# A change to a kernel

A Trainium2 kernel in raw Bass. Each change is traced through the code before it is run; then its result is given, and at the end why.

## The inputs

From the reference program:

~~~python
D_MODEL = 1024
BATCH = 1
SEQ = 256
DEPTH = 2
GRID_W = 64
CTX_LEN = 256
N_MOD = 9
SC_WIDTH = 512
SC_KSIZE = 3
ML_HEADS = 4
ML_DQK = 128
ML_DV = 256
ML_CHUNK = 64
ML_QK_W = ML_HEADS * ML_DQK
ML_V_W = ML_HEADS * ML_DV
DA_HEADS = 4
DA_HALF = 64
DA_DV = 2 * DA_HALF
DA_QK_W = DA_HEADS * 2 * DA_HALF
DA_V_W = DA_HEADS * DA_DV
Q_BLOCK = 128
ROPE_BASE = 10000.0
FFN_HIDDEN = 2816
ALPHA = (2 * DEPTH) ** 0.25
BETA = (8 * DEPTH) ** -0.25
LN_EPS = 1e-5
kernel_name = 'hybrid_conv_mlstm_diffattn_prefix_block'
_drawn_inputs = setup_inputs
def setup_inputs(seed: int = 0) -> dict:
    key = jax.random.key(seed)
    ks = iter(jax.random.split(key, 32))
    def nrm(shape, s):
        return jax.random.normal(next(ks), shape, jnp.float32) * s
    n_in = sum(mixer_split_sizes())
    f_off = 3 * SC_WIDTH + 2 * ML_QK_W + 2 * ML_V_W + 2 * ML_HEADS
    forget_bias = jnp.tile(jnp.linspace(3.0, 6.0, ML_HEADS, dtype=jnp.float32), 2)
    return {
        'x': nrm((BATCH, SEQ, D_MODEL), 1.0),
        'c': nrm((BATCH, D_MODEL), 1.0),
        'ctx': nrm((BATCH, CTX_LEN, D_MODEL), 1.0),
        'c_ctx': nrm((D_MODEL,), 1.0),
        'w_ada': nrm((DEPTH, D_MODEL, N_MOD * D_MODEL), 0.5 * D_MODEL ** -0.5),
        'b_ada': nrm((DEPTH, N_MOD * D_MODEL), 0.02),
        'ln_g': 1.0 + nrm((DEPTH, 3, D_MODEL), 0.02),
        'ln_b': nrm((DEPTH, 3, D_MODEL), 0.02),
        'ffn1_up': nrm((DEPTH, D_MODEL, 2 * FFN_HIDDEN), D_MODEL ** -0.5),
        'ffn1_down': nrm((DEPTH, FFN_HIDDEN, D_MODEL), BETA * FFN_HIDDEN ** -0.5),
        'ffn2_up': nrm((DEPTH, D_MODEL, 2 * FFN_HIDDEN), D_MODEL ** -0.5),
        'ffn2_down': nrm((DEPTH, FFN_HIDDEN, D_MODEL), BETA * FFN_HIDDEN ** -0.5),
        'w_in': nrm((DEPTH, D_MODEL, n_in), D_MODEL ** -0.5),
        'b_in': nrm((DEPTH, n_in), 0.02).at[:, f_off:f_off + 2 * ML_HEADS].add(forget_bias),
        'conv_w': nrm((DEPTH, SC_KSIZE, SC_WIDTH), SC_KSIZE ** -0.5),
        'w_sc': nrm((DEPTH, SC_WIDTH, D_MODEL), BETA * SC_WIDTH ** -0.5),
        'w_ml': nrm((DEPTH, ML_V_W, D_MODEL), BETA * ML_V_W ** -0.5),
        'w_da': nrm((DEPTH, DA_V_W, D_MODEL), BETA * DA_V_W ** -0.5),
        'w_o': nrm((DEPTH, D_MODEL, D_MODEL), BETA * D_MODEL ** -0.5),
        'lam_q1': nrm((DEPTH, DA_HALF), 0.1),
        'lam_k1': nrm((DEPTH, DA_HALF), 0.1),
        'lam_q2': nrm((DEPTH, DA_HALF), 0.1),
        'lam_k2': nrm((DEPTH, DA_HALF), 0.1),
        'da_norm_g': 1.0 + nrm((DEPTH, DA_DV), 0.02),
    }
def setup_inputs(seed=0):
    import zlib
    import numpy as np
    out = dict(_drawn_inputs(seed))
    spreads = {}
    factors = {'lam_q1': 3.371, 'lam_k1': 8.0, 'lam_q2': 8.0, 'lam_k2': 8.0, 'da_norm_g': 45.346}
    for name, (base, spread) in spreads.items():
        noise = np.random.default_rng([zlib.crc32(name.encode()), seed]).standard_normal(out[name].shape)
        drawn = base * np.exp(spread * noise) if base else spread * noise
        out[name] = jnp.asarray(drawn.astype(out[name].dtype))
    for name, factor in factors.items():
        out[name] = (out[name] * factor).astype(out[name].dtype)
    return out
~~~

## The kernel

This version passes the check below. Parts that the changes do not touch are left out, as marked.

~~~python
import math
import numpy as np
import concourse.bass as bass
from concourse import mybir
F32 = mybir.dt.float32
F32R = mybir.dt.float32r
ACT = mybir.ActivationFunctionType
ALU = mybir.AluOpType
AXX = mybir.AxisListType.X
P = 128
D = 1024
KD = D // P
SEG = 256
TOK = 2 * SEG
TT = TOK // P
DEPTH = 2
FH = 2816
KF = FH // P
N_IN = 9232
MG_COL = 4608
GRID_W = 64
HEADS = 4
# ... lines 23 to 28 left out
DOWN_K = [range(0, 6), range(6, 12), range(12, 17), range(17, 22)]
LAST_K = [range(0, 6), range(6, 12), range(12, 18), range(18, 22)]
# ... lines 31 to 37 stand in the diff
SEC = {"sb": 0, "cg": 4, "sx": 8, "mq": 12, "mk": 16, "mv": 20, "mo": 28,
       "dq": 36, "dk": 40, "dv": 44, "gs": 48, "gm": 56, "gd": 64}
ADA_OF = {(0, "up0"): 4, (0, "down0"): 13, (0, "up1"): 16, (1, "up0"): 25, (1, "down0"): 34}
UP_BODIES, DOWN_BODIES = KF // 2, KD // 2
# ... lines 42 to 48 left out
LAG = (0, 0, 2, 4)
# ... lines 50 to 53 left out
EARLY_SPLITS = sum(i < 8 for i in STAGE_SPLITS)
# ... lines 55 to 82 left out
def before(n, count, first=1):
# ... lines 84 to 98 left out
def u_count(n, order, k):
    if n == 0:
        return FIRST_ITEMS.index((order, ITEM_OF[k])) + 1
    return items_before(n, 0) + len(ITEM) * order + ITEM_OF[k] + 1
def xn_count(n, order, k):
    return items_before(n, 1) + len(ITEM) * order + ITEM_OF[k] + 1
def in_col(tile):
    return tile * P + (16 if tile >= 36 else 0)
def bias_at(layer, tile):
# ... lines 108 to 120 stand in the diff
    fill = [("dq", 0), ("sx", 2), ("sb", 2), ("cg", 3), ("dk", 0),
            ("dq", 1), ("sx", 3), ("sb", 3), ("dk", 1), ("mo", 0),
            ("dq", 2), ("mo", 1), ("mo", 2), ("mo", 3), ("dk", 2),
            ("dq", 3), ("mo", 4), ("mo", 5), ("dk", 3), ("mo", 6)]
    for h in range(HEADS):
        order += [("ml_v", h)] * (h == 0) + [("ml_s", h, s) for s in range(TT)] + [("ml_p", h)] + fill[0:2]
        order += [("ml_n", h, 0), ("ml_n", h, 1)] + fill[2:3] + [("qk_high", h + 1)] * (h + 1 < HEADS)
# ... lines 128 to 136 left out
def evacuation_order(order, layer, vector):
    order = [step for step in order if layer < DEPTH - 1 or step[0] not in ("ml_v", "ml_p")]
    for h in range(HEADS):
        if layer == DEPTH - 1:
            s3 = order.index(("ml_s", h, 3))
            order[s3], order[s3 + 1] = order[s3 + 1], order[s3]
        elif vector:
            n0 = order.index(("ml_n", h, 0))
            order[n0 - 1:n0 + 2] = order[n0:n0 + 2] + order[n0 - 1:n0]
    return order
ORDERS = [proj_order(layer) for layer in range(DEPTH)]
# ... lines 148 to 154 stand in the diff
    for step in order:
        if step[0] in EVAC_ENGINE:
# ... lines 157 to 163 left out
def attention_units(layer):
    tiles = range(2 if layer == DEPTH - 1 else 0, TT)
# ... lines 166 to 171 left out
        first = 4 * (head - 1)
# ... lines 173 to 186 left out
    order = []
# ... lines 188 to 217 left out
GATE_CHUNKS = [[step for step in order if step[0] in GATE_KN] for order in GATE_ORDERS]
assert [len(a) for a in GATE_CHUNKS] == [6 * KD] * DEPTH
def gate_nth(step):
    return {"gs": 0, "sc": 0, "gm": KD, "ml": KD, "gd": 2 * KD, "da": 2 * KD}[step[0]] + step[1]
PLANS, PROJ_R, PROJ_A, PROJ_D = zip(*(proj_plan(order) for order in ORDERS))
# ... lines 223 to 233 stand in the diff
    out, r, a, d = {}, 0, 4, 4
    for layer in range(DEPTH):
        for name in ("up0", "down0", "proj", "gate", "wo", "up1", "down1"):
            out[layer, name] = (r, a, d)
            kind = name.rstrip("01")
            r += {"up": CH_UP, "down": CH_DOWN, "proj": PROJ_R[layer], "gate": 6 * KD, "wo": CH_WO}[kind]
            a += {"up": KF, "down": 0, "proj": PROJ_A[layer], "gate": 3 * KD, "wo": 0}[kind]
# ... lines 241 to 243 left out
BASES, CHUNKS = bases()
# ... lines 245 to 247 left out
LATE = BASES[DEPTH - 1, "gate"][0]
assert LATE % RAW == 0
FIRST_SLOT = {2: RAW_LATE, 3: RAW_LATE + 1}
def raw_place(base, c, i=0, step=0):
    r = base + c
    if isinstance(i, int) and r + step * i in FIRST_SLOT:
        return FIRST_SLOT[r + step * i], 16, 0
    if r < LATE:
        late = 1 if isinstance(i, int) and r + step * i < RAW else 0
        room = r - 2 * RAW + 1 if isinstance(i, int) and r + step * i < 3 * RAW else r - RAW + 1
        return r % RAW, 16 * (r // RAW + late) + 16 * step // RAW * i, room + step * i
    slot = (r - LATE) % RAW_LATE
    before = LATE // RAW - 1 if slot < RAW else 0
    return (slot, 16 * (before + (r - LATE) // RAW_LATE + 1) + 16 * step // RAW_LATE * i,
            r - RAW_LATE + 1 + step * i)
# ... lines 263 to 274 left out
def build(nc, x, c, ctx, c_ctx, w_ada, b_ada, ln_g, ln_b, ffn1_up, ffn1_down, ffn2_up, ffn2_down,
# ... lines 276 to 278 left out
    def at(name, shape, dtype, offset=None):
        size = int(np.prod(shape[1:])) * 4
        if offset is None:
            offset = spot[0]
            spot[0] += (size + 31) // 32 * 32
        return nc.alloc_sbuf_tensor_at(name, shape, dtype, offset=offset)
# ... lines 285 to 291 left out
    value_bias = below("value_bias", [P, 3 * BLOCK], F32)
# ... lines 293 to 295 left out
    u_hi = at("u_hi", [P, KD, TOK], F32R)
    u_lo = at("u_lo", [P, KD, TOK], F32R)
    raw = at("raw", [P, RAW, D], F32)
    w_hi = at("w_hi", [P, SPLIT, D], F32R)
    w_lo = at("w_lo", [P, SPLIT, D], F32R)
    con = at("con", [P, 1032], F32)
    ident, mask_f, mask_b = con[:, 0:128], con[:, 128:256], con[:, 256:384]
# ... lines 303 to 315 left out
    gate = at("gate", [P, KD, 2], F32)
    neg_lam = at("neg_lam", [P, DEPTH], F32)
# ... lines 318 to 324 stand in the diff
    region = spot[0] = (spot[0] + P - 1) // (2 * P) * (2 * P) + P
    spot[0] += 96 * 1024
    scr = [at(f"scr{i}", [P, TOK], F32) for i in range(6)]
    assert spot[0] <= 229368, spot[0]
    KB = 1024
    ada_in_up = at("ada_in_up", [P, 2, 2 * BLOCK], F32, region + 88 * KB)
    ada_in_down = at("ada_in_down", [P, 2, 2 * BLOCK], F32, region + 96 * KB)
# ... lines 332 to 354 left out
    vaug = at("vaug", [P, TT, HEADS, 258], F32, region + 16 * KB)
# ... lines 356 to 393 left out
    dqk = at("dqk", [P, 8, TOK], F32, region + 80 * KB)
# ... lines 395 to 402 stand in the diff
        return 12 * layer + i + (4 if kind == "mo" else 0)
    def raw_tiles(slot, kt_n=KD):
        if slot < RAW:
            return raw[:, slot, :].rearrange("p (k n) -> p k n", n=P)[:, 0:kt_n, :]
        if slot >= RAW_LATE:
            return ada_in_up[:, slot - RAW_LATE, :].rearrange("p (k n) -> p k n", n=P)[:, 0:kt_n, :]
        return h[:, 0:kt_n, (slot - RAW) * P:(slot - RAW + 1) * P]
    def is_apart(r):
        return isinstance(r, int) and r in APART
# ... lines 412 to 419 stand in the diff
            hi, lo = apart_hi[:, :, :], apart_lo[:, :, :]
        else:
            own, seg = apart_rows(r)
            hi, lo = u_hi[:, own, seg], u_lo[:, own, seg]
            raw_view = raw[:, raw_slot, 0:kn * P].rearrange("p (k n) -> p k n", n=2 * P)
        return hi, lo, raw_view
    def first_half(a, second=False):
        return a[:, KD // 2:KD, :] if second else a[:, 0:KD // 2, :]
    def stage_parts(n):
        hi, lo = (stage_hi, stage_lo) if n < EARLY_SPLITS else (late_hi, late_lo)
        nth = n if n < EARLY_SPLITS else n - EARLY_SPLITS
        return hi[:, nth % 4, :], lo[:, nth % 4, :]
    def weight_tiles(r, slot, k):
        own = slice(k * P, (k + 1) * P)
# ... lines 434 to 438 left out
        own = slice(seg.start + k % 2 * P, seg.start + (k % 2 + 1) * P)
# ... lines 440 to 442 left out
    def split_room(r):
        if is_apart(r):
            return last_chunks(APART[r][0]) + 4 - 4 * KD
        if is_apart(r - SPLIT):
            return r - 2 * SPLIT + 1
        return r - SPLIT + 1
    ps = [nc.alloc_psum_tensor(f"ps{i}", [P, 512], F32) for i in range(8)]
    mean_of, spread_of = (ps[6], ps[4]), (ps[7], ps[5])
    LAST_DOWN = (4, 5)
# ... lines 452 to 459 stand in the diff
    cs_split, stage_hi_done, stage_lo_done, stage_used = (
        sem(n) for n in ("cs_split", "stage_hi_done", "stage_lo_done", "stage_used"))
    zeroed = sem("zeroed")
    rows_turned, cols_ready, cs_ready, lam_dot, lam_exp = (
        sem(n) for n in ("rows_turned", "cols_ready", "cs_ready", "lam_dot", "lam_exp"))
    x_turned, hi_done, lo_done, chunk_used, evac_act, evac_dve = (
        sem(n) for n in ("x_turned", "hi_done", "lo_done", "chunk_used", "evac_act", "evac_dve"))
    ada_copied, ada_done, ada_ev, g_hi_done, g_ready, sum_done = (
        sem(n) for n in ("ada_copied", "ada_done", "ada_ev", "g_hi_done", "g_ready", "sum_done"))
    ada_in = [sem(f"ada_in{i}") for i in range(2)]
    ada_mul, ada_turned, ada_totalled = (sem(n) for n in ("ada_mul", "ada_turned", "ada_totalled"))
    acc_stored, fold_landed, fold_half, fold_done = (
        sem(n) for n in ("acc_stored", "fold_landed", "fold_half", "fold_done"))
    ln_pivot, ln_pivot_out, ln_cent, ln_sq, ln_added, ln_rest = (
        sem(n) for n in ("ln_pivot", "ln_pivot_out", "ln_cent", "ln_sq", "ln_added", "ln_rest"))
    ln_cols, ln_mean, ln_var, ln_std, ln_inverse, ln_spread, ln_xn, half_done = (
        sem(n) for n in ("ln_cols", "ln_mean", "ln_var", "ln_std", "ln_inverse", "ln_spread", "ln_xn", "half_done"))
    u_first_done, u_whole_done = sem("u_first_done"), sem("u_whole_done")
    first_in = [sem(f"first_in{q}") for q in range(4)]
    first_hi, first_lo, first_mod = (sem(n) for n in ("first_hi", "first_lo", "first_mod"))
# ... lines 480 to 487 stand in the diff
    q_high, q_ready, k_high, k_ready = (sem(n) for n in ("q_high", "q_ready", "k_high", "k_ready"))
    ng_ready, s_ready, e_ready, pw_ready = (sem(n) for n in ("ng_ready", "s_ready", "e_ready", "pw_ready"))
    num_ready, hsum_ready, h_turned, ht_ready = (sem(n) for n in ("num_ready", "hsum_ready", "h_turned", "ht_ready"))
    sc_ready, smax_ready, p_ready, wgt_ready, wgt_turned, wt_ready, o_ready, o_copied, o_sq = (
        sem(n) for n in ("sc_ready", "smax_ready", "p_ready", "wgt_ready", "wgt_turned", "wt_ready",
                         "o_ready", "o_copied", "o_sq"))
    o_std, o_scaled, o_turned, yda_f, yda_h, yda_ready = (
        sem(n) for n in ("o_std", "o_scaled", "o_turned", "yda_f", "yda_h", "yda_ready"))
    ada_summed = sem("ada_summed")
    z_part, z_sum, z_hi_done, z_ready = (sem(n) for n in ("z_part", "z_sum", "z_hi_done", "z_ready"))
    gate_abs = sem("gate_abs")
# ... lines 499 to 505 stand in the diff
    dve_chain = sem("dve_chain")
    act_chain = sem("act_chain")
# ... lines 508 to 513 left out
    def t0_of(layer, x_only=True):
# ... lines 515 to 518 left out
        layer, i = (n - 1) // 3, (n - 1) % 3
# ... lines 520 to 528 left out
        layer, i = (n - 1) // 3, (n - 1) % 3
# ... lines 530 to 539 left out
    def query_tiles(layer, head, t=None):
# ... lines 541 to 577 left out
        kind, i = NTH_PROJ[n]
        _, _, a, d = PLANS[layer][kind, i]
        _, a0, d0 = BASES[layer, "proj"]
        return (evac_act, a0 + a + 1) if EVAC_ENGINE[kind] == "act" else (evac_dve, d0 + d + 1)
    def gate_temp(step):
        kind, k = step
# ... lines 584 to 587 left out
        step = GATE_CHUNKS[layer][n - 4]
        _, a0, d0 = BASES[layer, "gate"]
# ... lines 590 to 594 left out
    for layer in range(DEPTH):
# ... lines 596 to 603 left out
    def _(sp):
# ... lines 605 to 633 left out
        def load(place, src, kt_n):
            slot, _, split_before = place
# ... lines 636 to 652 left out
        def up(layer, f):
            base = BASES[layer, f"up{f}"][0]
            src = ups[f][layer].rearrange("(k p) n -> p k n", p=P)
            block = ADA_OF.get((layer, f"up{f}"))
            begin = ADA_BEGIN.get((layer, f"up{f}"))
            def body(i):
                has = block is not None and (not isinstance(i, int) or begin <= i < begin + ADA_UP)
                if has:
                    ada_layer = (block - begin + (i if isinstance(i, int) else PEELED)) // ADA_BLOCKS
                    nth = i - begin + (block - ADA_BLOCKS * ada_layer)
# ... lines 663 to 665 left out
                for q in range(4):
# ... lines 667 to 676 left out
                    if begin == 2 and isinstance(i, int) and i == 1 and q >= RAW:
                        sp.wait_ge(chunk_used, base)
# ... lines 679 to 686 left out
            if layer == DEPTH - 1 and f:
                sp.wait_ge(chunk_used, base)
                for dst, src_row in ((gain_row, ln_g), (shift_row, ln_b)):
                    sp.dma_start(dst[:, :], src_row[layer, 2].partition_broadcast(P)).then_inc(rows_landed, 16)
            if base == 0:
# ... lines 692 to 699 stand in the diff
                body(i)
            body(UP_BODIES - 1)
        def down(layer, f):
            base = BASES[layer, f"down{f}"][0]
            src = downs[f][layer].rearrange("(k p) n -> p k n", p=P)
            block = ADA_OF.get((layer, f"down{f}"))
            pending = ADA_OF[layer, f"up{f}"] + ADA_UP - 1 if ADA_BEGIN.get((layer, f"up{f}")) == 2 else None
            def body(i):
                ada = block is not None and isinstance(i, int) and i < ADA_DOWN[layer]
                for q in range(8):
                    ks = (LAST_K if is_apart(base + 8 * i + q) else DOWN_K)[q % 4]
                    load(raw_place(base, q, i, 8), columns(src[:, ks[0]:ks[-1] + 1, :], q // 4 * P, 2 * i * P), len(ks))
                    if ada and q >= 4:
                        if q == 4:
                            sp.wait_ge(g_ready, KF * (2 * layer + f + 1))
# ... lines 715 to 717 left out
                    if i and block is not None and i <= ADA_DOWN[layer] and q in (2, 3):
# ... lines 719 to 721 left out
        def mixer(layer):
            base = BASES[layer, "proj"][0]
            src = w_in[layer].rearrange("(k p) n -> p k n", p=P)
# ... lines 725 to 734 stand in the diff
                    load(raw_place(r, 0), src[:, :, col:col + P], KD)
                if step == ("mq", 3):
# ... lines 737 to 744 stand in the diff
            if base == LATE:
                sp.wait_ge(lo_done, LATE)
                sp.wait_ge(h_ready, KD * 5)
            for n, (kind, k) in enumerate(GATE_CHUNKS[layer]):
                if kind in SIGMOIDS:
                    col = in_col(SEC[kind] + k)
# ... lines 751 to 761 left out
        for layer in range(DEPTH):
# ... lines 763 to 773 left out
    def _(pe):
# ... lines 775 to 795 left out
        def slab(i, es=range(2)):
# ... lines 797 to 803 left out
            for e in es:
# ... lines 805 to 808 left out
                else:
                    hi, lo = stage_parts(n)
# ... lines 811 to 832 left out
        def chunk(r, slot, bank, parts, cols_of, first=True, last=True, ready=None, signal=chunk_used,
                  after_k=None, then=None):
# ... lines 835 to 1017 left out
        def down(layer, f):
# ... lines 1019 to 1027 left out
            def part(q, i, cols_of, signal=chunk_used, bank=None, after_k=None, then=None):
# ... lines 1029 to 1076 left out
        def proj(layer, step):
            r, n, _, _ = PLANS[layer][step]
            base, a0, d0 = BASES[layer, "proj"]
            t = slice(t0_of(layer, step[0] in X_ONLY), TOK)
            if n >= 4:
                earlier = [m for m in range(n) if PROJ_BANK[m] == PROJ_BANK[n]]
                pe.wait_ge(*proj_done(layer, earlier[-1]))
                if n > BESIDE_ML[-1]:
                    pe.wait_ge(hsum_ready, nth_out(layer, HEADS - 1, TT - 1) + 1)
                chunk(base + r, (base + r) % SPLIT, PROJ_BANK[n], of(u_hi, u_lo, range(KD), t), t)
            elif n == 3:
                interleaved(base, 3 * layer + 1)
            if n == 3 + len(X_FIRST):
                pe.wait_ge(u_ready, u_count(3 * layer + 1, 1, KD - 1))
        def values(layer, step):
# ... lines 1092 to 1098 stand in the diff
            for t in range(TT):
                own = slice(t * P, (t + 1) * P)
                if part == 0:
# ... lines 1102 to 1122 stand in the diff
            for t in range(TT):
                m = pe.transpose(ps[7][:, t * P:(t + 1) * P], gt[0][:, t * P:(t + 1) * P], ident)
            m.then_inc(gate_turn, 1)
        def ml_scores(layer, head, s):
# ... lines 1127 to 1133 stand in the diff
                    own = slice(64 * n, 64 * n + 64)
                    m = pe.matmul(ps[4 + n][:, t0:TOK], head_rows[own, head:head + 1].to_broadcast([64, P]),
# ... lines 1136 to 1139 left out
            if s == 1:
                pe.wait_ge(gate_act, 5 * layer + 5)
# ... lines 1142 to 1219 left out
        def gated_chunk(layer, step):
# ... lines 1221 to 1224 left out
            hi, lo = {"sc": (ysc_hi, ysc_lo), "ml": (yml_hi, yml_lo), "da": (yda_hi, yda_lo)}.get(kind, (u_hi, u_lo))
# ... lines 1226 to 1232 left out
        def mixer(layer):
# ... lines 1234 to 1255 left out
            def part(e, i, cols_of, signal=chunk_used, ready=None, after_k=None, then=None):
# ... lines 1257 to 1278 left out
        for layer in range(DEPTH):
# ... lines 1280 to 1285 left out
    def _(act):
        chain = [0]
        def link(ins):
            chain[0] += 1
            ins.then_inc(act_chain, 1)
# ... lines 1291 to 1307 stand in the diff
            for d in tiles:
                act.wait_ge(x_turned, d + 1)
# ... lines 1310 to 1321 left out
        def first_high(q, second):
            slot, landed, _ = raw_place(q, 0)
            hi, _, whole = split_views(q, q, slot, KD)
# ... lines 1325 to 1343 left out
        def modulate(n, order, ks):
            s, seg = seg_order(n)[order]
            for k in ks:
# ... lines 1347 to 1353 left out
                if n and not by_pool(n, order, item):
# ... lines 1355 to 1358 left out
                    act.activation(u32_of(n, k), h[:, k, seg], ACT.Identity, scale=mod_a[:, k, s:s + 1],
                                   bias=mod_b[:, k, s:s + 1])
                m = act.activation(u_hi[:, k, seg], h[:, k, seg], ACT.Identity, scale=mod_a[:, k, s:s + 1],
                                   bias=mod_b[:, k, s:s + 1])
# ... lines 1363 to 1381 left out
        def squares(n, ks, order=0):
# ... lines 1383 to 1513 left out
        def scale_tiles(n, ks):
            for k in ks:
# ... lines 1516 to 1520 left out
                act.activation(scaled_h[:, k, :], h[:, k, SEG:TOK], ACT.Identity, scale=res_g[:, k:k + 1],
                               bias=small[:, 1:2]).then_inc(h_scaled, 1)
        def split_y(y, src, hi, k, t0):
            act.wait_ge(yf_ready, y + 1)
            act.activation(hi[:, k, t0:TOK], src[:, t0:TOK], ACT.Copy).then_inc(y_hi_done, 1)
        def proj(layer, step):
            kind, i = step
# ... lines 1528 to 1534 stand in the diff
            if kind == "sb":
# ... lines 1536 to 1541 left out
            bias = cols[:, ct, cc:cc + 1]
            if kind == "cg":
                dst, func = cgt[:, t0:TOK], ACT.Identity
                if i == 0:
                    act.wait_ge(u_ready, u_count(3 * layer + 1, 1, KD - 1))
                if i:
                    act.wait_ge(evac_dve, d0 + PLANS[layer]["sx", i - 1][3] + 1)
            elif kind == "mq":
                dst, func = qt[:, i, t0:TOK], ACT.Identity
            elif kind == "mo":
                dst, func = scr[i % 2][:, t0:TOK], ACT.Tanh
                act.wait_ge(yf_ready, y - 1 if i >= 2 else y_number(layer, "sb", 3) + 1)
            else:
                act.wait_ge(s_ready, TT * (HEADS * layer + i + 1))
                dst, func = dqk[:, i if kind == "dq" else 4 + i, t0:TOK], ACT.Identity
# ... lines 1557 to 1574 left out
        def ml_scores(layer, head, s):
# ... lines 1576 to 1581 left out
            for n in range(2):
# ... lines 1583 to 1586 left out
                for b, e in found:
                    cuts = [(b, e)]
                    if diag is not None and b <= diag * P < e:
                        own = slice(diag * P, (diag + 1) * P)
                        link(act.activation(xt[:, n, own], ps[4 + n][:, own], ACT.Relu, scale=-1.0,
                                            bias=nam[:, s, row:row + 1]))
                        m = act.activation(xt[:, n, own], xt[:, n, own], ACT.Exp, scale=-1.0)
                        cuts = [(b, diag * P), ((diag + 1) * P, e)]
                    for cb, ce in cuts:
                        if cb < ce:
                            m = act.activation(xt[:, n, cb:ce], ps[4 + n][:, cb:ce], ACT.Exp,
                                               bias=am[:, s, row:row + 1])
                m.then_inc(e_ready, 1)
        def ml_turned(layer, head):
            t0 = t0_of(layer)
            act.wait_ge(h_turned, nth_out(layer, head, TT - 1) + 1)
# ... lines 1603 to 1605 left out
        def swap_halves(layer, i):
            kind = ("dq", i) if i < 4 else ("dk", i - 4)
            g = 8 * layer + ROPES.index(i)
            act.wait_ge(evac_act, BASES[layer, "proj"][1] + PLANS[layer][kind][2] + 1)
# ... lines 1610 to 1612 left out
            for q in range(4):
                m = act.activation(scr[2 + g % 2][32 * q:32 * q + 32, 0:SEG],
# ... lines 1615 to 1621 stand in the diff
        def ml_weights(layer, head):
            act.wait_ge(s_ready, TT * (HEADS * layer + head + 1))
            for s in range(TT):
# ... lines 1625 to 1629 left out
        def ml_high(layer, head):
            base, a0, d0 = BASES[layer, "proj"]
            t = slice(t0_of(layer), TOK)
            act.wait_ge(evac_act, a0 + PLANS[layer]["mq", head][2] + 1)
# ... lines 1634 to 1640 left out
        def queries_high(layer, head, t=None):
            cols_of, done, n = query_tiles(layer, head, t)
            place = slice(cols_of.start - query_place(layer, head), cols_of.stop - query_place(layer, head))
# ... lines 1644 to 1837 left out
        for order in range(2):
# ... lines 1839 to 1843 left out
        for layer in range(DEPTH):
# ... lines 1845 to 1848 left out
        for layer in range(DEPTH):
# ... lines 1850 to 1862 left out
    def _(pool):
# ... lines 1864 to 1893 left out
        def first_u():
            pool.wait_ge(evac_act, 4)
            pool.wait_ge(evac_dve, 4)
            for nth, (order, item) in enumerate(FIRST_ITEMS):
# ... lines 1898 to 1904 left out
                if nth:
                    m.then_inc(u_first_done, 1)
        first_u()
        for layer in range(DEPTH):
# ... lines 1909 to 1916 stand in the diff
                fold_sums(ADA_OF[0, "up1"], ADA_UP)
        pool.wait_ge(up_spread, 2)
        for n in range(CH_UP):
# ... lines 1920 to 1929 left out
    def _(dve):
        chain = [0]
        def link(ins):
            chain[0] += 1
            ins.then_inc(dve_chain, 1)
            dve.wait_ge(dve_chain, chain[0])
        def mark(ins):
            chain[0] += 1
            ins.then_inc(dve_chain, 1)
# ... lines 1939 to 1954 stand in the diff
        link(dve.memset(small[:, 0:1], EPS))
        dve.memset(small[:, 1:2], 0.0).then_inc(zeroed, 1)
        def place_x(tiles):
            for d in tiles:
                dve.wait_ge(x_turned, d + 1)
                dve.tensor_copy(h[:, d, :], ps[d % 4][:, :]).then_inc(evac_dve, 1)
        def stage_low(n):
            hi, lo = stage_parts(n)
            dve.wait_ge(stage_hi_done, n + 1)
            dve.tensor_tensor(lo, stage[:, STAGE_SPLITS[n], :], hi.bitcast(F32), ALU.subtract).then_inc(stage_lo_done, 1)
        def first_low(q, second):
            hi, lo, whole = split_views(q, q, raw_place(q, 0)[0], KD)
            dve.wait_ge(*((hi_done, q + 1) if second else (first_hi, q + 1)))
            dve.tensor_tensor(first_half(lo, second), first_half(whole, second), first_half(hi, second).bitcast(F32),
                              ALU.subtract).then_inc(lo_done if second else first_lo, 1)
# ... lines 1970 to 1975 left out
        def ada_place(block, layer, total):
            first = 4 * block - layer * MODT
            m0 = 4 * block
            if isinstance(block, int):
                bias, dst = cols[:, layer, first:first + 4], mods[:, m0:m0 + 4, :]
            else:
                bias, dst = cols[:, layer, bass.ds(first, 4)], mods[:, bass.ds(m0, 4), :]
# ... lines 1983 to 2088 left out
        def add_squares(n, ks, order=0):
# ... lines 2090 to 2124 left out
        def take_mean(n, order, k0, k1):
            _, seg = seg_order(n)[order]
# ... lines 2127 to 2130 left out
        def scaled(n, order, item):
            _, seg = seg_order(n)[order]
# ... lines 2133 to 2142 left out
        def all_items(n, order, taken, splits_of=None):
# ... lines 2144 to 2169 left out
        def add_branch(tile, bank, t0, evac, total, paired=False):
# ... lines 2171 to 2176 left out
                                             h[:, tile, seg], ALU.mult, ALU.add)
            m.then_inc(evac_dve, 1)
# ... lines 2179 to 2191 stand in the diff
            t0 = t0_of(layer) if f else 0
            block = ADA_OF.get((layer, f"up{f}"))
            begin = ADA_BEGIN.get((layer, f"up{f}"))
            def body(i):
                has, inner = block is not None, not isinstance(i, int)
# ... lines 2197 to 2295 left out
        def down(layer, f):
# ... lines 2297 to 2331 left out
            if two:
# ... lines 2333 to 2365 left out
                variance(n, 1)
                inverse(n, 1)
# ... lines 2368 to 2375 stand in the diff
                add_squares(n, (6,))
                dve.wait_ge(chunk_used, base + 8 * i + 8)
# ... lines 2378 to 2403 left out
        def split_y(y, src, hi, lo, k, t0):
            dve.wait_ge(y_hi_done, y + 1)
            dve.tensor_tensor(lo[:, k, t0:TOK], src[:, t0:TOK], hi[:, k, t0:TOK].bitcast(F32),
                              ALU.subtract).then_inc(y_ready, 1)
        def proj(layer, step):
            kind, i = step
            base, a0, d0 = BASES[layer, "proj"]
# ... lines 2411 to 2417 stand in the diff
            if kind == "mk":
                dve.wait_ge(chunk_used, base + r + 1)
                dve.tensor_scalar(kt[:, i, :], bank[:, :], bias, DQK ** -0.5, ALU.add, ALU.mult).then_inc(evac_dve, 1)
            elif kind == "sx":
                dve.wait_ge(chunk_used, base + r + 1)
                dve.wait_ge(evac_act, a0 + PLANS[layer]["cg", i][2] + 1)
# ... lines 2424 to 2448 left out
        def values(layer, step):
            kind, i = step
# ... lines 2451 to 2473 stand in the diff
            swapped = scr[2 + g % 2][:, 0:SEG]
# ... lines 2475 to 2478 left out
        def flip(dst, src):
# ... lines 2480 to 2483 left out
        def gates(layer, part):
            raw_g, lf, ln1, ia, la = gt[1], gt[2], gt[3], gt[4], gt[5]
            ones, fsum, gmax, top = gt[6], gt[7], gt[2], gt[0]
            if part == 0:
                dve.memset(vaug[:, :, :, 256:257], 1.0)
                dve.memset(vaug[:, :, :, 257:258], 0.0)
                dve.wait_ge(gate_act, 5 * layer + 1)
# ... lines 2491 to 2578 left out
        def queries_low(layer, head, t=None):
# ... lines 2580 to 2849 left out
        for layer in range(DEPTH):
# ... lines 2851 to 2858 left out
    row, col = np.arange(P)[:, None], np.arange(P)[None, :]
# ... lines 2860 to 2875 left out
def kernel(**inputs):
# ... lines 2877 to 2880 left out
    for name in _INS + ["consts"]:
        a = constants() if name == "consts" else np.ascontiguousarray(inputs[name])
        arrays[f"in_{name}"] = a
        args.append(nc.dram_tensor(f"in_{name}", a.shape, mybir.dt.from_np(a.dtype), kind="ExternalInput").ap())
    args.append(nc.dram_tensor("out_0", (1, SEG, D), F32, kind="ExternalOutput").ap())
# ... lines 2886 to 2888 left out
~~~

## The check

Each version is built for the chip and then run in the instruction-level simulator with its race detector on. The run must end, and the outputs must be finite and agree with the reference within bounds. A version can fail by a data race, a semaphore race, a deadlock, NaN or inf, wrong values, a read of memory that it has not written, or a refusal by the build. The simulator fills memory that was never written with NaN and refuses most reads of bytes that still belong to an earlier tile.

## Change 1, to the kernel above

~~~diff
--- before.py
+++ after.py
@@ -31,7 +31,7 @@
 RAW = 2
 RAW_LATE = 4
 SPLIT = 4
-CH_UP, CH_DOWN, CH_PROJ, CH_WO = 2 * KF, 4 * KD, 48, KD
+CH_UP, CH_DOWN, CH_PROJ, CH_WO = 2 * KF, 4 * KD, 52, KD
 BLOCK = 4 * P
 FOLDS = 8
 ADA_BLOCKS = N_MOD * D // BLOCK
@@ -108,13 +108,13 @@
     if layer == 0:
         return 2, tile
     return (2, 72 + tile) if tile < 36 else (3, tile - 36)
-GATES_BEHIND = (0, 4, 5, 8)
+GATES_BEHIND = (4, 7, 9, 12)
 def proj_order(layer):
     order = [("mq", i) for i in range(4)] + [("cg", 0), ("sx", 0), ("sb", 0), ("cg", 1)]
-    for n in range(12):
-        order.append(("mk", n) if n < 4 else ("mv", n - 4))
-        if n in (6, 8):
-            order.append(("qk_high" if n == 6 else "qk_low", 0))
+    for n in range(16):
+        order.append(("mk", n - 4) if 4 <= n < 8 else ("mv", n if n < 4 else n - 4))
+        if n in (10, 12):
+            order.append(("qk_high" if n == 10 else "qk_low", 0))
         if n in GATES_BEHIND:
             order.append(("gates", GATES_BEHIND.index(n)))
     order += [("sx", 1), ("sb", 1), ("ml_gates", 0), ("cg", 2)]
@@ -148,7 +148,10 @@
 ROPES = [step[1] for step in ORDERS[0] if step[0] == "rope"]
 EVAC_ENGINE = {"mq": "act", "mk": "dve", "mv": "dve", "cg": "act", "sx": "dve", "sb": "dve",
                "mo": "act", "dv": "dve", "dq": "act", "dk": "act"}
-VALUES = {"mv": 0, "dv": 2}
+VALUES = {"mv": 0, "dv": 3}
+VALUE_TILES = (("mv", 0, 2), ("mv", 2, 2), ("mv", 4, 4), ("dv", 0, 4))
+GATE_COLS = 16
+VALUE_WIDTH = [n * P + (GATE_COLS if group == 0 else 0) for group, (_, _, n) in enumerate(VALUE_TILES)]
 X_ONLY = {"cg", "sx", "sb", "mq", "mo", "dq"}
 def proj_plan(order):
     plan, r, n, a, d = {}, 0, 0, 0, 0
@@ -223,11 +226,17 @@
 NTH_PROJ = {v[1]: k for k, v in PLANS[0].items()}
 FIRST_ML = sum(step[0] in EVAC_ENGINE for step in ORDERS[0][:ORDERS[0].index(("ml_s", 0, 0))])
 BESIDE_ML = range(FIRST_ML - 3, FIRST_ML + 5 * HEADS)
-assert [NTH_PROJ[n] for n in (FIRST_ML - 5, FIRST_ML - 4)] == [("mv", 6), ("mv", 7)] and FIRST_ML % 4 == 3
+assert [NTH_PROJ[n] for n in (FIRST_ML - 5, FIRST_ML - 4)] == [("mv", 10), ("mv", 11)] and FIRST_ML % 4 == 3
 FIRST_AFTER = (0, 1, 3, 5)
-X_FIRST = ORDERS[0][4:ORDERS[0].index(("mk", 0))]
+X_FIRST = ORDERS[0][4:ORDERS[0].index(("mv", 0))]
 PROJ_BANK = [n % (2 if n in BESIDE_ML else 4) for n in range(CH_PROJ)]
 assert all(n % 4 == v[1] % 4 for n, v in NTH_PROJ.items() if v[0] in VALUES)
+assert all(PLANS[layer][step][0] == n for layer in range(DEPTH) for n, step in NTH_PROJ.items())
+def value_width(c):
+    step = NTH_PROJ.get(c)
+    if step is None or step[0] not in VALUES or VALUE_WIDTH[VALUES[step[0]] + step[1] // 4] == BLOCK:
+        return None
+    return VALUE_WIDTH[VALUES[step[0]] + step[1] // 4]
 SCORE_ML = (6, 7, 2, 3)
 NUMERATOR = ((6, 7), (2, 3))
 def bases():
@@ -318,7 +327,6 @@
     lam_e = at("lam_e", [P, DEPTH, 2], F32)
     gate_bias = at("gate_bias", [P, DEPTH], F32)
     small = at("small", [P, 16], F32)
-    wg_in = at("wg_in", [P, KD, 16], F32)
     att = at("att", [P, 2, 10], F32)
     stat = at("stat", [P, 2, 8], F32)
     up_col = at("up_col", [P, 4, 2], F32)
@@ -395,8 +403,7 @@
     qs = at("qs", [P, 2, 2, TOK], F32R, 1152)
     ks_even = at("ks_even", [P, 2, TOK], F32R, 1152 + 8 * KB)
     ks_odd = at("ks_odd", [P, 8, TOK], F32R, region + 80 * KB)
-    wg_hi = at("wg_hi", [P, KD, P], F32R, region + 56 * KB)
-    wg_lo = at("wg_lo", [P, KD, P], F32R, region + 60 * KB)
+    gate_rows = at("gate_rows", [P, TT, P], F32, region + 56 * KB)
     apart_hi = at("apart_hi", [P, 6, P], F32R, region + 88 * KB)
     apart_lo = at("apart_lo", [P, 6, P], F32R, region + 92 * KB)
     def y_number(layer, kind, i):
@@ -412,8 +419,11 @@
     def apart_rows(r):
         n, q = APART[r]
         return slice(3 * q - 3, 3 * q - 3 + len(LAST_K[q]) // 2), seg_order(n)[1][1]
-    def split_views(r, slot, raw_slot, kn):
+    def split_views(r, slot, raw_slot, kn, width=None):
         raw_view = raw_tiles(raw_slot, kn)
+        if width is not None:
+            return [a.rearrange("p (k n) -> p k n", k=2)[:, :, 0:width]
+                    for a in (w_hi[:, slot, :], w_lo[:, slot, :], raw[:, raw_slot, :])]
         if not is_apart(r):
             hi, lo = (w[:, slot, :].rearrange("p (k n) -> p k n", n=P)[:, 0:kn, :] for w in (w_hi, w_lo))
         elif APART[r][1] == 0:
@@ -452,8 +462,9 @@
     OUT_BANKS = ((2, 3), (4, 1))
     def sem(name):
         return nc.alloc_semaphore(name)
-    const_in, x_landed, rows_in, lam_landed, gate_in, wg_landed = (
-        sem(n) for n in ("const_in", "x_landed", "rows_in", "lam_landed", "gate_in", "wg_landed"))
+    const_in, x_landed, rows_in, lam_landed, gate_in = (
+        sem(n) for n in ("const_in", "x_landed", "rows_in", "lam_landed", "gate_in"))
+    gates_landed = [sem(f"gates_landed{i}") for i in range(RAW)]
     ident_in, const_rest = sem("ident_in"), sem("const_rest")
     raw_in = [sem(f"raw_in{i}") for i in range(RAW_LATE + len(FIRST_SLOT))]
     stage_in = [[sem(f"stage_in{b}_{j}") for j in range(4)] for b in range(4)]
@@ -480,8 +491,8 @@
     cols_mod, u_hi_done, u_ready, h_ready = (sem(n) for n in ("cols_mod", "u_hi_done", "u_ready", "h_ready"))
     yf_ready, y_hi_done, y_ready = (sem(n) for n in ("yf_ready", "y_hi_done", "y_ready"))
     bias_landed, v_summed, rot_done, rope_done = (sem(n) for n in ("bias_landed", "v_summed", "rot_done", "rope_done"))
-    wg_ready, mg_done, gate_act, gate_dve, gate_turn = (
-        sem(n) for n in ("wg_ready", "mg_done", "gate_act", "gate_dve", "gate_turn"))
+    mg_done, gate_act, gate_dve, gate_turn = (
+        sem(n) for n in ("mg_done", "gate_act", "gate_dve", "gate_turn"))
     ng_split = sem("ng_split")
     qk_high, qk_ready = sem("qk_high"), sem("qk_ready")
     pv_high, pv_split = sem("pv_high"), sem("pv_split")
@@ -499,7 +510,7 @@
     out_turned, out_ready, out_done = (sem(n) for n in ("out_turned", "out_ready", "out_done"))
     rows_landed, h_scaled, ln_factor, tail_scaled, tail_summed, tail_ready = (
         sem(n) for n in ("rows_landed", "h_scaled", "ln_factor", "tail_scaled", "tail_summed", "tail_ready"))
-    wg_cleared, rest_added = sem("wg_cleared"), sem("rest_added")
+    rows_cleared, rest_added = sem("rows_cleared"), sem("rest_added")
     extra_ready, up_cols, up_spread, up_moved, up_scaled = (
         sem(n) for n in ("extra_ready", "up_cols", "up_spread", "up_moved", "up_scaled"))
     delta, inverse_std = scr[5][:, 0:SEG], scr[5][:, SEG:TOK]
@@ -692,8 +703,6 @@
                 sp.dma_start(con[:, P:1024], consts[:, P:1024]).then_inc(const_rest, 16)
             if f == 0:
                 wait(sp, chunk_used, BASES[layer, "up0"][0])
-                sp.dma_start(wg_in[:, :, :], w_in[layer, :, MG_COL:MG_COL + 16].rearrange("(k p) n -> p k n", p=P)
-                             ).then_inc(wg_landed, 16)
             for i in range(1, PEELED):
                 body(i)
             with sp.Fori(PEELED, UP_BODIES - 1) as i:
@@ -725,10 +734,14 @@
             for step in ORDERS[layer]:
                 if step[0] in VALUES:
                     slot, _, split_before = raw_place(base + PLANS[layer][step][0], 0)
-                    k, col = step[1] % 4 * 2, in_col(SEC[step[0]] + step[1] // 4 * 4)
+                    group, k = VALUES[step[0]] + step[1] // 4, step[1] % 4 * 2
+                    kind, tile, n = VALUE_TILES[group]
+                    col, dst = in_col(SEC[kind] + tile), raw[:, slot, :].rearrange("p (k n) -> p k n", k=2)
                     sp.wait_ge(lo_done, split_before)
-                    sp.dma_start(raw[:, slot, :].rearrange("p (k n) -> p k n", k=2), src[:, k:k + 2, col:col + BLOCK]
-                                 ).then_inc(raw_in[slot], 16)
+                    sp.dma_start(dst[:, :, 0:n * P], src[:, k:k + 2, col:col + n * P]).then_inc(raw_in[slot], 16)
+                    if group == 0:
+                        sp.dma_start(dst[:, :, n * P:n * P + GATE_COLS], src[:, k:k + 2, MG_COL:MG_COL + GATE_COLS]
+                                     ).then_inc(gates_landed[step[1] % RAW], 16)
                 elif step[0] in EVAC_ENGINE:
                     r = base + PLANS[layer][step][0]
                     col = in_col(SEC[step[0]] + step[1])
@@ -737,8 +750,8 @@
                     if layer:
                         sp.wait_ge(*proj_done(layer - 1, CH_PROJ - 1))
                         sp.wait_ge(sc_ready, 2 * len(attention_units(layer - 1)[0]))
-                    for kind, n in (("mv", 2), ("dv", 1)):
-                        first, col = VALUES[kind] * BLOCK, in_col(SEC[kind])
+                    for kind, nth, n in (("mv", 0, 2), ("dv", 2, 1)):
+                        first, col = nth * BLOCK, in_col(SEC[kind])
                         sp.dma_start(value_bias[:, first:first + n * BLOCK],
                                      b_in[layer, col:col + n * BLOCK].partition_broadcast(P)).then_inc(bias_landed, 16)
             base = BASES[layer, "gate"][0]
@@ -1092,7 +1105,7 @@
             kind, i = step
             r, n, _, _ = PLANS[layer][step]
             base, part = BASES[layer, "proj"][0], i % 4
-            slot = (base + r) % SPLIT
+            slot, width = (base + r) % SPLIT, VALUE_WIDTH[VALUES[kind] + i // 4]
             pe.wait_ge(lo_done, base + r + 1)
             if part == 0 and kind == "dv":
                 pe.wait_ge(hsum_ready, nth_out(layer, HEADS - 1, TT - 1) + 1)
@@ -1102,21 +1115,18 @@
                     earlier = [m for m in range(n) if PROJ_BANK[m] == t]
                     pe.wait_ge(*proj_done(layer, earlier[-1]))
                 for e in range(2):
-                    k, cols_of = 2 * part + e, slice(e * BLOCK, (e + 1) * BLOCK)
+                    k, cols_of = 2 * part + e, slice(e * BLOCK, e * BLOCK + width)
                     wh, wl = w_hi[:, slot, cols_of], w_lo[:, slot, cols_of]
-                    pe.matmul(ps[t][:, :], u_hi[:, k, own], wh, start=(k == 0), stop=False)
-                    pe.matmul(ps[t][:, :], u_lo[:, k, own], wh, start=False, stop=False)
-                    m = pe.matmul(ps[t][:, :], u_hi[:, k, own], wl, start=False, stop=(k == KD - 1))
+                    pe.matmul(ps[t][:, 0:width], u_hi[:, k, own], wh, start=(k == 0), stop=False)
+                    pe.matmul(ps[t][:, 0:width], u_lo[:, k, own], wh, start=False, stop=False)
+                    m = pe.matmul(ps[t][:, 0:width], u_hi[:, k, own], wl, start=False, stop=(k == KD - 1))
                 if part == 3 and t < TT - 1:
                     m.then_inc(v_summed, 1)
             m.then_inc(chunk_used, 1)
         def gates(layer):
-            pe.wait_ge(wg_ready, layer + 1)
-            for k in range(KD):
-                pe.wait_ge(u_ready, u_count(3 * layer + 1, 1, k))
-                for n, (w, a) in enumerate(((wg_hi, u_hi), (wg_hi, u_lo), (wg_lo, u_hi))):
-                    m = pe.matmul(ps[6][:, :], w[:, k, :], a[:, k, :], start=(n == 0 and k == 0),
-                                  stop=(n == 2 and k == KD - 1))
+            pe.wait_ge(evac_dve, BASES[layer, "proj"][2] + PLANS[layer]["mv", 3][3] + 1)
+            for t in range(TT):
+                m = pe.transpose(ps[6][:, t * P:(t + 1) * P], gate_rows[:, t, :], ident)
             m.then_inc(mg_done, 1)
         def gates_turn(layer):
             pe.wait_ge(gate_dve, layer + 1)
@@ -1127,7 +1137,7 @@
             t0 = t0_of(layer)
             u = HEADS * layer + head
             if s == 0:
-                pe.wait_ge(evac_dve, BASES[layer, "proj"][2] + PLANS[layer]["mv", 7][3] + 1)
+                pe.wait_ge(evac_dve, BASES[layer, "proj"][2] + PLANS[layer]["mv", 11][3] + 1)
                 pe.wait_ge(ng_split, layer + 1)
                 wait(pe, ht_ready, u)
                 for n in range(2):
@@ -1291,17 +1301,17 @@
             act.wait_ge(act_chain, chain[0])
         def silu_table():
             act.activation(small[:, 15:16], small[:, 0:1], ACT.Silu)
-        def split(r, slot, place, kn=KD):
+        def split(r, slot, place, kn=KD, width=None):
             wait(act, chunk_used, split_room(r))
             raw_slot, landed, _ = place
             act.wait_ge(raw_in[raw_slot], landed)
-            hi, _, whole = split_views(r, slot, raw_slot, kn)
+            hi, _, whole = split_views(r, slot, raw_slot, kn, width)
             act.activation(hi, whole, ACT.Copy).then_inc(hi_done, 1)
-        def ahead(base, c, i=0, step=0, kn=KD):
+        def ahead(base, c, i=0, step=0, kn=KD, width=None):
             r = base + c + SPLIT
             if isinstance(i, int) and r + step * i >= CHUNKS:
                 return
-            split(r + step * i, r % SPLIT, raw_place(base, c + SPLIT, i, step), kn)
+            split(r + step * i, r % SPLIT, raw_place(base, c + SPLIT, i, step), kn, width)
         for a, tile, r0, n in VECTOR_ROWS[0::2]:
             act.dma_start(rows[r0:r0 + n, tile, :], a).then_inc(rows_in, 16)
         def place_x(tiles):
@@ -1528,7 +1538,10 @@
             base, a0, d0 = BASES[layer, "proj"]
             r, n, a, d = PLANS[layer][step]
             t0 = t0_of(layer, kind in X_ONLY)
-            ahead(base, r)
+            later = NTH_PROJ.get(r + SPLIT, (None, 0))
+            if later[0] == "mv" and later[1] < 4:
+                act.wait_ge(gates_landed[later[1] % RAW], 16 * (2 * layer + later[1] // RAW + 1))
+            ahead(base, r, width=value_width(r + SPLIT))
             if kind in ("sx", "mk", "mv", "dv"):
                 return
             y = y_number(layer, kind, i)
@@ -1615,7 +1628,7 @@
                                    dqk[32 * (q ^ 1):32 * (q ^ 1) + 32, i, SEG:TOK], ACT.Copy)
             m.then_inc(rot_done, 1)
         def ml_values(layer, head):
-            act.wait_ge(evac_dve, BASES[layer, "proj"][2] + PLANS[layer]["mv", 7][3] + 1)
+            act.wait_ge(evac_dve, BASES[layer, "proj"][2] + PLANS[layer]["mv", 11][3] + 1)
             if head:
                 act.wait_ge(num_ready, nth_out(layer, head - 1, TT - 1) + 1)
             act.activation(vaug_hi[:, :, :], vaug[:, :, head, :], ACT.Copy).then_inc(pv_high, 1)
@@ -1909,8 +1922,7 @@
             fold_sums(ADA_OF[layer, "up0"], ADA_UP)
             fold_sums(ADA_OF[layer, "down0"], ADA_DOWN[layer])
             pool.wait_ge(chunk_used, BASES[layer, "down0"][0] + 4 * KD)
-            for w in (wg_hi, wg_lo):
-                pool.memset(w[:, :, :].bitcast(F32), 0.0).then_inc(wg_cleared, 1)
+            pool.memset(gate_rows[:, :, :], 0.0).then_inc(rows_cleared, 1)
             late_sums(3 * layer + 2)
             if layer == 0:
                 whole_tiles(2)
@@ -1939,16 +1951,16 @@
             return chain[0]
         def after(value):
             dve.wait_ge(dve_chain, value)
-        def split(r, slot, place, kn=KD):
+        def split(r, slot, place, kn=KD, width=None):
             dve.wait_ge(hi_done, r + 1)
             wait(dve, chunk_used, split_room(r))
-            hi, lo, whole = split_views(r, slot, place[0], kn)
+            hi, lo, whole = split_views(r, slot, place[0], kn, width)
             dve.tensor_tensor(lo, whole, hi.bitcast(F32), ALU.subtract).then_inc(lo_done, 1)
-        def ahead(base, c, i=0, step=0, kn=KD):
+        def ahead(base, c, i=0, step=0, kn=KD, width=None):
             r = base + c + SPLIT
             if isinstance(i, int) and r + step * i >= CHUNKS:
                 return
-            split(r + step * i, r % SPLIT, raw_place(base, c + SPLIT, i, step), kn)
+            split(r + step * i, r % SPLIT, raw_place(base, c + SPLIT, i, step), kn, width)
         dve.memset(gate_bias[:, :], 0.0).then_inc(zeroed, 1)
         dve.memset(cs_whole[:, :, :], 0.0)
         dve.memset(cs_parts[:, :, :].bitcast(F32), 0.0)
@@ -2179,13 +2191,6 @@
             dve.wait_ge(evac_dve, evac)
             wait(dve, sum_done, total)
             dve.tensor_tensor(scr[5][:, t0:TOK], scr[5][:, t0:TOK], h[:, tile, t0:TOK], ALU.add).then_inc(sum_done, 1)
-        def gate_weights(layer):
-            dve.wait_ge(wg_cleared, 2 * (layer + 1))
-            dve.wait_ge(wg_landed, 16 * (layer + 1))
-            hi, lo = (w[:, :, :].rearrange("p k (q n) -> p k q n", q=4)[:, :, :, 0:4] for w in (wg_hi, wg_lo))
-            whole = wg_in[:, :, :].rearrange("p k (q n) -> p k q n", q=4)
-            link(dve.tensor_copy(hi, whole))
-            dve.tensor_tensor(lo, whole, hi.bitcast(F32), ALU.subtract).then_inc(wg_ready, 1)
         def up(layer, f):
             base, a0, d0 = BASES[layer, f"up{f}"]
             g0 = KF * (2 * layer + f)
@@ -2368,8 +2373,6 @@
                 low_half(n, 0, 4)
                 taken = take_mean(n, 1, 0, 4), take_mean(n, 1, 4, KD)
                 all_items(n, 1, taken, BASES[layer, "proj"][0] if n == 4 else None)
-                if f == 0:
-                    gate_weights(layer)
             else:
                 dve.wait_ge(chunk_used, base + 8 * i + 4)
                 late_branch(n, 6, 0, 0)
@@ -2411,7 +2414,7 @@
             r, n, a, d = PLANS[layer][step]
             t0 = t0_of(layer, kind in X_ONLY)
             bank = ps[PROJ_BANK[n]]
-            ahead(base, r)
+            ahead(base, r, width=value_width(r + SPLIT))
             y = y_number(layer, kind, i)
             ct, cc = bias_at(layer, SEC[kind] + i)
             bias = cols[:, ct, cc:cc + 1]
@@ -2451,23 +2454,31 @@
             base = BASES[layer, "proj"][0]
             r = PLANS[layer][step][0]
             if i % 4 < 3:
-                ahead(base, r)
+                ahead(base, r, width=value_width(r + SPLIT))
                 return
             group = VALUES[kind] + i // 4
-            bias = value_bias[:, group * BLOCK:(group + 1) * BLOCK]
+            _, tile, tiles = VALUE_TILES[group]
+            first = 2 * BLOCK * (kind == "dv") + tile * P
+            bias = value_bias[:, first:first + tiles * P]
             dve.wait_ge(bias_landed, 32 * (layer + 1))
+            if group == 0:
+                dve.wait_ge(rows_cleared, layer + 1)
             for t in range(TT):
                 if t < TT - 1:
-                    dve.wait_ge(v_summed, 3 * (3 * layer + group) + t + 1)
+                    dve.wait_ge(v_summed, 3 * (4 * layer + group) + t + 1)
                 else:
                     dve.wait_ge(chunk_used, base + r + 1)
                 if kind == "mv":
-                    dst, n = vaug[:, t, 2 * group:2 * group + 2, 0:2 * P], 2
+                    dst, n = vaug[:, t, tile // 2:(tile + tiles) // 2, 0:2 * P], tiles // 2
                 else:
                     dst, n = dav[:, t, :, :], HEADS
-                dve.tensor_tensor(dst, ps[t][:, :].rearrange("p (h n) -> p h n", h=n),
-                                  bias.rearrange("p (h n) -> p h n", h=n), ALU.add).then_inc(evac_dve, 1)
-            ahead(base, r)
+                m = dve.tensor_tensor(dst, ps[t][:, 0:tiles * P].rearrange("p (h n) -> p h n", h=n),
+                                      bias.rearrange("p (h n) -> p h n", h=n), ALU.add)
+                if group == 0:
+                    m = dve.tensor_copy(gate_rows[:, t, :].rearrange("p (q n) -> p q n", q=4)[:, :, 0:HEADS],
+                                        ps[t][:, tiles * P:tiles * P + GATE_COLS].rearrange("p (q n) -> p q n", q=4))
+                m.then_inc(evac_dve, 1)
+            ahead(base, r, width=value_width(r + SPLIT))
         def rope(layer, i):
             xs = dqk[:, i, SEG:TOK]
             g = 8 * layer + ROPES.index(i)
~~~

### Trace

**Step 1. The hunks, in order.**
- `CH_PROJ` 48→52.
- `GATES_BEHIND` and `proj_order` become 16 steps: mv0-3, mk0-3, mv4-11.
- `VALUES` dv 2→3; new `VALUE_TILES`, `GATE_COLS`, `VALUE_WIDTH`.
- Assertion, `X_FIRST`, new `value_width`.
- `wg_in` removed (512 B); `wg_hi`/`wg_lo` become `gate_rows` at region+56 KB.
- `split_views` gains a width.
- Semaphores: `wg_landed` and `wg_ready` go, `gates_landed[2]` comes, `wg_cleared` is renamed `rows_cleared`.
- SP: load of `wg_in` removed, value loads narrowed, gate columns loaded into raw, value bias addressed by `nth`.
- PE: `values` narrowed; `gates` becomes transposes into ps[6].
- `mv,7` becomes `mv,11` in two waits.
- ACT: width passed on, wait on `gates_landed`.
- Pool: one memset of `gate_rows`.
- DVE: width passed on, `gate_weights` removed, evacuation rewritten.

**Step 2. Numbering.** mq0-3 are 0-3, then cg0, sx0, sb0, cg1 are 4-7. For n = 0..3 come mv0-3 at 8-11; n = 4..7 give `("mk", n - 4)` at 12-15; n = 8..15 give mv4-11 at 16-23. sx1, sb1, cg2 are 24-26. With `FIRST_ML` = 27, 27 % 4 = 3 holds, and 22, 23 are mv10, mv11, as asserted. Value chunks start at 8, 16 and 20, so n % 4 = i % 4; dv shifts by 4 and keeps its residue. The count is 4·5 (mq, cg, sx, sb, mk) + 12 mv + 8 mo + 4 dq + 4 dk + 4 dv = 52, which is `CH_PROJ`. `X_FIRST` still has four entries, so the PE wait for all of u falls at n = 7 as before.

**Step 3. Does the shift break raw slots or split slots?** Each projection grows by 4, so `LATE` grows by 8. `LATE % RAW` stays 0, residues mod `SPLIT` stay, and `raw_place` computes counts from `LATE`. `proj_plan`'s body is left out; the new assertion requires chunk number equal to n, and every step takes one chunk in a total of 52.

**Step 4. Widths.** `VALUE_WIDTH` is [272, 256, 512, 512]. Both engines call `value_width(r + SPLIT)`: r = 4..7 gives 272, r = 8..11 targets mk and gives None, r = 12..15 gives 256, r = 16..19 and 44..47 give None (full), r ≥ 48 finds no entry. In `split_views` the width view is [P, 2, 0:width] with row pitch 512, and PE reads `slice(e * BLOCK, e * BLOCK + width)`: 0..272 and 512..784. They agree. Bytes beyond the width are not read. ACT `Copy` and DVE subtract both go through this view, and DVE reaches cg's and mv's chunks through `proj` and `values`, each passing the width.

**Step 5. The loads.** Group 0 gets columns 0:256 from tile 20 and 256:272 from `MG_COL`, two k rows each. Group 1 begins at tile 22, group 2 at tile 24 with 4 tiles; all 8 mv tiles are covered. For mv0 ACT waits `gates_landed[0]` ≥ 16·(2·layer+1), mv1 [1] the same, mv2 [0] ≥ 16·(2·layer+2), mv3 [1] likewise. Could two DMAs be in flight on one of these semaphores? mv2's load waits `lo_done` at `split_before` = r − 1, meaning mv0's low split is finished, and that followed `hi_done`, which followed ACT's wait on mv0's gate columns. So one at a time. DVE reads raw only behind `hi_done`, hence behind the same landing. In layer 1 the counts start from 32, matching 2 per slot per layer.

**Step 6. PSUM in `values`.** At part 0 of mv0 (n = 8) the earlier users of banks 0..3 are n = 4..7, waited by `proj_done`. Only k = 0 has start, the span is 272 fp32 in one bank, and the group closes at k = 7. mk0 (n = 12, bank 0) waits for mv0's count, the first of the four evacuation increments, which is t = 0; mk1 the second, and so on. For group 0 that increment hangs on `tensor_copy`, the second reader of the bank. Does this leave the vaug write unsignalled? The VectorE queue is a strict FIFO, and PROJ's count is still four increments for four chunks; consumers of vaug wait much later, at mv11. That closes.

`v_summed` rises 3 per group and 12 per layer: `3 * (4 * layer + group) + t + 1` gives 1..3, 4..6, 7..9, 10..12, then 13.. in layer 1. Right.

**Step 7. Evacuated shapes.** Heads `tile // 2:(tile + tiles) // 2` are 0:1, 1:2, 2:4, with n = 1, 1, 2 and 256 columns each. Bias starts at 0, 256, 512, and for dv 1024; the DMA puts mv at 0..1024 and dv at `2 * BLOCK`. One PSUM input per instruction, fp32, legal.

**Step 8. `gate_rows` contents.** Old weights put gate 4q+j at column 32q+j, so ps[6] row 32q+j. Now the copy writes `(q n)` with n = 32, 0:4, from 16 columns with n = 4, then a transpose gives row 32q+j over the tokens. Same layout, same three products. Untouched columns are zero from the Pool memset; DVE waits `rows_cleared` ≥ layer + 1, one increment per layer. All four transposes are 128×128 fp32 with fp32 `ident`, into 128-column pieces of one bank; nothing accumulates.

**Step 9. Order around `gates`.** PE waits for mv3's evacuation count (all four t). Is ps[6] still held by the layer norm mean? The removed waits on `u_ready` are covered by the wait at n = 7, which precedes these transposes on PE. `gate_rows` is 2 KB inside the former 8 KB, zeroed behind the same wait; its last read is again the gate step after mk0. The neighbours written in the longer window are vaug (16 to 32.2 KB), away from 56 KB. Other tenants of 56 KB are in omitted lines, but the old weights lived from the same memset up to this step. In layer 1 the memset waits for down's chunks, long after layer 0's transposes.

vaug is written from n = 11 instead of 15. DVE has waited for chunk 12 of the projection, so the down matmuls are over, and u's second order is complete by the n = 7 wait. The mk steps between do not read vaug's place as printed, and gates part 0 already wrote into vaug.

**Step 10. Cycles.** DVE at mv3 needs PE's chunk 11 and Pool's memset; PE needs `lo_done` 12, given at r = 7. ACT at mk0 splits r = 16 behind chunk_used 13; PE's mk0 needs mv0's evacuation, then gates needs mv3's, both before DVE's own gate part. DVE then waits on ACT, ACT on `mg_done`. No loop. Parts 1, 2, 3 stand behind mk3, mv5, mv8, with qk_high between 2 and 3 and qk_low just before 3, as before. Each engine walks the same order here, and no value evacuation is crossed midway. kt for head 0 (n = 12) precedes qk_high (after n = 18).

**Step 11. Leftovers.** The removed `wg_ready` and `wg_landed` have no printed waiter left. The semaphore total is unchanged. Space shrinks by 512 B, a multiple of the region's rounding. Whether an omitted line still names `("mv", 7)` or dv's old group cannot be seen.

**Step 12. Weighing.** No fault has been found. The riskiest new access is ACT's read of the 16 gate columns in raw, closed by `act.wait_ge(gates_landed[later[1] % RAW], ...)`; next is vaug's earlier write, closed by the `v_summed` waits and the move to `mv,11`. The forecast is a pass, with the residue in the omitted memory map.

Verdict before the run: it passes the check (chance of passing: 86 in 100).

### Result

The version passed the check. It also gave the right result on a Trainium2 chip.

## Why change 1 passed

A near version failed with a semaphore race:

~~~text
SemaphoreRace: Activation (I-13935) waits for semaphore $105 gates_landed >= 16, which can be met by SP (I-484) (incremented it to 16) and also by SP (I-487) (incremented it to 32): on hardware the wait may pass after either.
~~~

From that version to this one:

~~~diff
--- before.py
+++ after.py
@@ -465,5 +465,5 @@
     const_in, x_landed, rows_in, lam_landed, gate_in = (
         sem(n) for n in ("const_in", "x_landed", "rows_in", "lam_landed", "gate_in"))
-    gates_landed = sem("gates_landed")
+    gates_landed = [sem(f"gates_landed{i}") for i in range(RAW)]
     ident_in, const_rest = sem("ident_in"), sem("const_rest")
     raw_in = [sem(f"raw_in{i}") for i in range(RAW_LATE + len(FIRST_SLOT))]
@@ -742,5 +742,5 @@
                     if group == 0:
                         sp.dma_start(dst[:, :, n * P:n * P + GATE_COLS], src[:, k:k + 2, MG_COL:MG_COL + GATE_COLS]
-                                     ).then_inc(gates_landed, 16)
+                                     ).then_inc(gates_landed[step[1] % RAW], 16)
                 elif step[0] in EVAC_ENGINE:
                     r = base + PLANS[layer][step][0]
@@ -1541,5 +1541,5 @@
             later = NTH_PROJ.get(r + SPLIT, (None, 0))
             if later[0] == "mv" and later[1] < 4:
-                act.wait_ge(gates_landed, 16 * (4 * layer + later[1] + 1))
+                act.wait_ge(gates_landed[later[1] % RAW], 16 * (2 * layer + later[1] // RAW + 1))
             ahead(base, r, width=value_width(r + SPLIT))
             if kind in ("sx", "mk", "mv", "dv"):
~~~

Each group 0 value chunk is filled by two DMAs, and ACT needs a separate wait for the gate columns. With `RAW` = 2, SP may issue mv1's gate load while mv0's is unfinished. In the near version both added 16 to one `gates_landed`, so ACT's wait for 16 could be met by SP (I-484) or by SP (I-487). The first two increments of that semaphore, to 16 and to 32, are the mv0 and mv1 gate loads of layer 0. The message states the rule: different increments can meet one wait. The DMA page gives the chip's side of it: engines finish independently, so when two DMAs in flight share a semaphore, the later one's increments can fill a count meant for the earlier one alone. ACT might therefore split gate columns that had not landed.

The passing version increments `gates_landed[step[1] % RAW]`, one semaphore per raw slot, and ACT waits for `16 * (2 * layer + later[1] // RAW + 1)`: 16 then 32 in layer 0, 48 then 64 in layer 1. Within one slot the loads are serial. mv2's load waits for `lo_done` at `r - RAW + 1`, which covers mv0's low split. That split waits for `hi_done`, and ACT makes the high split only after its `gates_landed` wait. So no later increment on that semaphore can be pending when the wait is met.

The trace in hindsight. The forecast was right. Step 5 decided it: it asked whether two DMAs could be in flight on one `gates_landed` semaphore and closed this through `lo_done` at r − 1, `hi_done` and ACT's own wait. The near version's message confirms that this was the real risk.

Step 9 is false in one figure, "16 to 32.2 KB": vaug takes 4·4·258·4 = 16512 B and ends at 32.125 KB, still below 56 KB. Its sentence that DVE has waited for chunk 12 before it writes vaug holds only for the last tile: for t = 0 to 2 the printed wait is on `v_summed`, whose increments sit on PE matmuls of that same chunk, so the down matmuls are still over.

Step 4's "44..47" for dv and step 9's other tenants of 56 KB rested on left-out lines. Step 6 let VectorE's FIFO stand for completion of the unsignalled vaug write. The simulator pass settles these doubts for the checker; the chip run shows only a right result.

To carry over. When a change adds a second DMA per buffer slot with its own completion semaphore, count how many of those DMAs can be in flight on each semaphore, and follow the chain from the consumer's wait to the issue of the next load on it.
